# A change to a kernel

A Trainium2 kernel in raw Bass. Each change is traced through the code before it is run; then its result is given, and at the end why.

## The inputs

From the reference program:

~~~python
D_MODEL = 1024
BATCH = 1
SEQ = 128
DEPTH = 1
DEC_BATCH = 1
DEC_SEQ = 2048
PAST_LEN = 128
GRID_W = 64
N_DIR = 2
D_MIX = D_MODEL
NORM_EPS = 1e-6
D_LRU = D_MIX // 4
LRU_BLOCKS = 4
LRU_BW = D_LRU // LRU_BLOCKS
CONV_W = 4
LRU_C = 8.0
D_RW = 3 * D_MIX // 8
RW_HD = 64
RW_HEADS = D_RW // RW_HD
RW_R_W = 64
RW_R_A = 64
RW_R_G = 128
RW_GN_EPS = 64e-5
D_GLA = D_MIX - D_LRU - D_RW
GLA_HEADS = 4
GLA_DV = D_GLA // GLA_HEADS
GLA_DK = GLA_DV // 2
D_GLA_K = GLA_HEADS * GLA_DK
GLA_R = 16
GLA_TAU = 16.0
GLA_CHUNK = 64
RW_COLS = 3 * D_RW + 2 * RW_R_W + 2 * RW_R_A + RW_R_G
GLA_COLS = 2 * D_GLA_K + 2 * D_GLA + N_DIR * GLA_R
N_IN = 2 * D_LRU + RW_COLS + GLA_COLS
N_EXPERTS = 16
D_EXPERT = 1024
EC_FACTOR = 2
kernel_name = 'hybrid_lru_rwkv7_gla_ec_moe_diffusion_step'
~~~

The reference program's inputs, by name, type and shape:

~~~text
x_prompt: float32 [1, 128, 1024]
x_sample: float32 [1, 2048, 1024]
c: float32 [1, 1024]
state_lru: float32 [1, 1, 2, 256]
state_rwkv: float32 [1, 1, 2, 6, 64, 64]
state_gla: float32 [1, 1, 2, 4, 48, 96]
c_ctx: float32 [1024]
norm1_g: float32 [1, 1024]
norm2_g: float32 [1, 1024]
w_ada: float32 [1, 1024, 6144]
b_ada: float32 [1, 6144]
w_in: float32 [1, 1024, 3232]
lru_conv_w: float32 [1, 4, 256]
lru_conv_b: float32 [1, 256]
lru_wa: float32 [1, 2, 4, 64, 64]
lru_ba: float32 [1, 2, 256]
lru_wx: float32 [1, 2, 4, 64, 64]
lru_bx: float32 [1, 2, 256]
lru_lambda: float32 [1, 2, 256]
rw_mu: float32 [1, 2, 1536]
rw_w0: float32 [1, 2, 384]
rw_w2: float32 [1, 2, 64, 384]
rw_a0: float32 [1, 2, 384]
rw_a2: float32 [1, 2, 64, 384]
rw_g2: float32 [1, 128, 384]
rw_kk: float32 [1, 384]
rw_ka: float32 [1, 384]
rw_rk: float32 [1, 2, 6, 64]
rw_ln_w: float32 [1, 384]
rw_ln_b: float32 [1, 384]
gla_wg2: float32 [1, 2, 16, 192]
gla_bg: float32 [1, 2, 192]
gla_norm_w: float32 [1, 4, 96]
w_out: float32 [1, 1024, 1024]
w_router: float32 [1, 1024, 16]
w_gate: float32 [1, 16, 1024, 1024]
w_up: float32 [1, 16, 1024, 1024]
w_down: float32 [1, 16, 1024, 1024]
final_norm_g: float32 [1024]
~~~

## The kernel

This version passes the check below. Parts that the changes do not touch are left out, as marked.

~~~python
from contextlib import ExitStack
import numpy as np
import concourse.bass as bass
from concourse import mybir
F32 = mybir.dt.float32
F32R = mybir.dt.float32r
U32 = mybir.dt.uint32
ALU = mybir.AluOpType
ACT = mybir.ActivationFunctionType
AX = mybir.AxisListType
P = 128
D = 1024
KD = D // P
T_CTX, T_LAT = 128, 2048
T = T_CTX + T_LAT
# ... lines 16 to 18 left out
BANK = 512
# ... lines 20 to 22 left out
D_RW = RW_HEADS * RW_HD
GLA_HEADS, GLA_DK, GLA_DV = 4, 48, 96
D_GLA = GLA_HEADS * GLA_DV
# ... lines 26 to 31 left out
C = 64
NCH = T // C
NCH_CTX = T_CTX // C
LEVELS = 6
REC = 4 * C
N_EXP, D_EXP = 16, 1024
CAP_LAT, CAP_CTX = 2 * T_LAT // N_EXP, 2 * T_CTX // N_EXP
EPS = 1e-6
TOK_BLOCKS = [(b, min(BANK, T - b)) for b in range(0, T, BANK)]
class Stage:
# ... lines 42 to 50 left out
    def sb(self, name, shape, dt=F32):
        return self.stack.enter_context(self.nc.sbuf_tensor(f"{self.name}_{name}", shape, dt))
    def ps(self, name, shape=(P, BANK)):
        return self.stack.enter_context(self.nc.psum_tensor(f"{self.name}_{name}", list(shape), F32))
    def sem(self, name):
        self.sems[name] = self.nc.alloc_semaphore(name=f"{self.name}_{name}")
        return self.sems[name]
# ... lines 58 to 64 left out
        self.ident, self.g_row = st.sb("ident", [P, P]), st.sb("g", [P, D])
# ... lines 66 to 74 left out
def stage_modulation(nc, parts, c, c_ctx, w_ada, b_ada):
    NB, RING = MOD_FIRST // BANK, 4
    GROUPS, GAP = KD // 2, P // 4
    ROWS = GAP * (GROUPS - 1) + 2
    assert GROUPS == 4
    assert MOD_FIRST == 2 * D and NB == 4
    with Stage(nc, "mod") as st:
# ... lines 82 to 84 left out
        ones, picks = st.sb("ones", [ROWS, 2, P]), st.sb("picks", [ROWS, 2])
        acc, spread = [st.ps(f"acc{u}") for u in range(2)], [st.ps(f"spread{u}") for u in range(4)]
        cvec_in, bias_in, silu_done, ones_done = (st.sem(n) for n in ("cvec_in", "bias_in", "silu_done", "ones_done"))
        w_in = [st.sem(f"w_in{r}") for r in range(RING)]
        half_done, biased, spread_mm = st.sem("half_done"), st.sem("biased"), st.sem("spread_mm")
# ... lines 90 to 95 left out
        with st.block() as block:
# ... lines 97 to 122 left out
            def _(pe):
                def spread_out(b):
# ... lines 125 to 177 left out
        for j, step in enumerate(steps):
# ... lines 179 to 181 left out
    first, last = behind // 2 + 1, tiles // 2
    for at in range(2 * first):
# ... lines 184 to 188 left out
    for at in range(2 * last, tiles + behind):
# ... lines 190 to 206 left out
def project_norm(nc, parts, w_in, hT, vt):
    TILES = T // P
    with Stage(nc, "norm") as st:
        ident, scale_row, shift_row, x, x_in = parts.ident, parts.scale_row, parts.shift_row, parts.x, parts.x_in
# ... lines 211 to 344 left out
GREC = 4 * C
# ... lines 346 to 353 left out
def project_and_prepare(nc, a, hT, mods, proj, lact, mixT, rec, v_rows, decay, gate, bonus, vt, grec):
    NB = len(MIX_BLOCKS)
    UNITS = len(MIX_COLS) * NB
    W = MIX_BLOCKS[0][1]
# ... lines 358 to 383 left out
    with Stage(nc, "mix") as st:
# ... lines 385 to 389 left out
        ps = [st.ps(f"ps{b}") for b in range(4)]
# ... lines 391 to 401 left out
        ident, keep = at(P), at(BANK)
        shared = top
        ones = at(P)
# ... lines 405 to 538 left out
        with st.block() as block:
# ... lines 540 to 967 left out
            def _(act):
# ... lines 969 to 1025 left out
                def gates_out(b):
                    tn = MIX_BLOCKS[b][1]
                    for i in range(HP):
# ... lines 1029 to 1031 left out
                        act.copy(gat[i][:, 0:tn], ps[i][:, 0:tn]).then_inc(gate_out, 1)
# ... lines 1033 to 1048 left out
                def low_rank_out(m, d):
# ... lines 1050 to 1057 left out
                    act.activation(sg[d][:, 0:tn], ps[0][:, 0:tn], ACT.Sigmoid, bias=par[:, i, 4 + d:5 + d]).then_inc(sig_ready, 1)
                    act.wait_ge(a2_mm, 2 * m + d + 1)
                    act.activation(av[d][:, 0:tn], ps[1][:, 0:tn], ACT.Sigmoid, bias=par[:, i, 6 + d:7 + d]).then_inc(a_ready, 1)
                def key_norm_out(m):
# ... lines 1062 to 1067 left out
                    act.activation(rn[:, 0:tn], ps[3][:, 0:tn], ACT.Ln, bias=par[:, 0, 9:10]).then_inc(ln_done, 1)
                    act.wait_ge(ln_done, m + 1)
                    act.activation(rn[:, 0:tn], rn[:, 0:tn], ACT.Exp, scale=-0.5).then_inc(rn_ready, 1)
                def values_out(m):
# ... lines 1072 to 1074 left out
                    act.copy(vts[0:tn, :, :].rearrange("p x c -> p (x c)"), ps[3][0:tn, :]).then_inc(v_out, 1)
# ... lines 1076 to 1082 left out
                def totals(m, d):
# ... lines 1084 to 1089 left out
                    end = 0 if d else C - 1
                    act.copy(total[:, d, 0:tn // C].unsqueeze(2), in_chunks(sg[d][:, 0:tn])[:, :, end:end + 1]).then_inc(tot_done, 1)
                def turn_gd():
                    act.wait_ge(gd_in, 16)
                    act.copy(gd[0:2 * GLA_R, 0:T_CTX], qk_out[0:2 * GLA_R, 0:T_CTX]).then_inc(gd_turned, 1)
                    act.copy(gd[0:2 * GLA_R, T_CTX:T].rearrange("p (c r) -> p c r", r=GRID_H), column_major(qk_out[0:2 * GLA_R, :])).then_inc(gd_turned, 1)
                def gla_keys(x, part):
                    s = GLA_DK ** -0.5 if x % 2 == 0 else 1.0
                    if part == 0:
# ... lines 1099 to 1103 left out
                        act.activation(qk_out[:, 0:T_CTX], qk[:, 0:T_CTX], ACT.Copy, scale=s).then_inc(qk_copied, 1)
                    else:
                        act.activation(qk_out[:, T_CTX:T].rearrange("p (c r) -> p c r", r=GRID_H), column_major(qk), ACT.Copy, scale=s).then_inc(qk_copied, 1)
                def gla_magnitudes(g):
                    j, tn, u = g // GNB, GLA_BLOCKS[g % GNB][1], g % 2
                    act.wait_ge(gpar_in, 16 * 8)
                    for d in range(2):
# ... lines 1111 to 1113 left out
                        act.activation(gab[u][d][:, 0:tn], ps[2 * u + d][:, 0:tn], ACT.Abs, bias=gb[:, d, j:j + 1]).then_inc(absd, 1)
# ... lines 1115 to 1181 left out
            def _(dve):
                def keep_low(ct):
# ... lines 1184 to 1187 left out
                    dve.tensor_tensor(wlo[ct % 2][:, :, 0:width], raw[:, :, 0:width], whi[ct % 2][:, :, 0:width], ALU.subtract).then_inc(low, 1)
# ... lines 1189 to 1204 left out
                def modulation_out(q):
                    dve.wait_ge(mod_mm, q + 1)
                    dve.wait_ge(mod_b_in[q % 2], 16 * (q // 2 + 1))
                    dve.tensor_tensor(mod_row[q % 2][0:2, :], ps[q % 2][0:2, :], mod_row[q % 2][0:2, :], ALU.add).then_inc(mod_done, 1)
                def softplus():
                    e, y, y2, s, neg, pos = (soft_t[:, x, :] for x in (1, 0, 2, 3, 4, 5))
                    k = 0
                    def step(ins):
                        nonlocal k
                        k += 1
                        ins.then_inc(soft, 1)
                        dve.wait_ge(soft, k)
# ... lines 1217 to 1264 left out
                def lru_scan(q):
# ... lines 1266 to 1272 left out
                    if t0:
                        runs = [(0, tn, state if d else hid0[:, t0 - 1:t0])]
                        if d == 0:
                            dve.wait_ge(lru_end, q)
                    else:
                        runs = [(0, T_CTX, 0.0), (T_CTX, tn, carry[:, 0:1] if d else state)]
# ... lines 1279 to 1281 left out
                    if d == 0:
                        last.then_inc(lru_end, 1)
                        if t0 == 0:
                            dve.wait_ge(lru_end, q + 1)
                            dve.tensor_copy(ends[:, 0, i:i + 1], hid0[:, T_CTX - 1:T_CTX]).then_inc(ended, 1)
# ... lines 1287 to 1335 left out
                def sums(m):
# ... lines 1337 to 1342 left out
                    for d in range(2):
                        dve.wait_ge(cum_ready, 2 * m + d + 1)
                        dve.tensor_tensor(ebm[d][:, 0:tn], cum[d][:, 0:tn], sg[d][:, 0:tn], ALU.subtract).then_inc(arg_ready, 1)
                def bonus_value(m):
# ... lines 1347 to 1350 left out
                    dve.tensor_tensor(v, ps[2][:, 0:tn], v, ALU.mult).then_inc(bonus_out, 1)
# ... lines 1352 to 1397 left out
                def gla_bias(g):
                    j, tn, u = g // GNB, GLA_BLOCKS[g % GNB][1], g % 2
                    for d in range(2):
# ... lines 1401 to 1403 left out
                        dve.tensor_scalar(gx[u][d][:, 0:tn], ps[2 * u + d][:, 0:tn], gb[:, d, j:j + 1], 0.0, ALU.add, ALU.min).then_inc(biased, 1)
                def gla_sums(g):
                    tn, u = GLA_BLOCKS[g % GNB][1], g % 2
                    for d in range(2):
                        dve.wait_ge(lnd, 2 * g + d + 1)
                        dve.wait_ge(biased, 2 * g + d + 1)
                        dve.tensor_tensor(gx[u][d][:, 0:tn], gx[u][d][:, 0:tn], gab[u][d][:, 0:tn], ALU.subtract).then_inc(la_done, 1)
# ... lines 1411 to 1416 left out
                for n in range(SLOTS):
# ... lines 1418 to 1456 left out
                    if m is not None:
                        sums(m)
# ... lines 1459 to 1465 left out
                    if n == GLA_AT + 2:
                        zero_gla()
                    g = item(n, GLA_AT + 5, GLA_STEP, GLA_N)
                    if g is not None:
                        gla_sums(g)
                    g = item(n, GLA_AT + 4, GLA_STEP, GLA_N)
                    if g is not None:
                        gla_bias(g)
# ... lines 1474 to 1480 stand in the diff
    NL = LEVELS - 1
    NB = 3
# ... lines 1483 to 1489 stand in the diff
    with Stage(nc, "scn") as st:
        con = st.sb("con", [P, W])
        per_d = 2 * C + LEVELS * C
        later = [con[:, g * per_d:g * per_d + C] for g in range(G)]
        upto = [con[:, g * per_d + C:g * per_d + 2 * C] for g in range(G)]
        m_lev = [con[:, g * per_d + 2 * C:(g + 1) * per_d].rearrange("p (l s) -> p l s", l=LEVELS) for g in range(G)]
        eye = con[:, G * per_d:G * per_d + C]
        plain = [st.sb(f"plain{u}", [P, G * UN, REC]) for u in range(NB)]
        SV = [st.sb(f"SV{u}", [P, G, UN, 2, C]) for u in range(NB)]
        Vc = [st.sb(f"Vc{u}", [P, G, UN, C]) for u in range(NB)]
        LM = [[st.sb(f"LM{g}{u}", [P, UN, LEVELS, C]) for g in range(G)] for u in range(2)]
        Ti, Ui = ([[st.sb(f"{x}{g}{u}", [P, UN, C]) for g in range(G)] for u in range(2)] for x in ("T", "U"))
        Ys, KR, Xs, Sd = ([st.sb(f"{x}{g}", [P, UN, C]) for g in range(G)] for x in ("Ys", "KR", "X", "Sd"))
# ... lines 1503 to 1508 left out
        gcon = st.sb("gcon", [P, WG])
# ... lines 1510 to 1514 left out
        QF, KF = ([st.sb(f"{x}{g}", [P, LEVELS, GN, C]) for g in range(G)] for x in ("QF", "KF"))
# ... lines 1516 to 1520 left out
        bank = [st.ps(f"b{b}") for b in range(8)]
# ... lines 1522 to 1537 left out
        con_in, rec_in, grec_in, plain_in = st.sem("con_in"), rings("rec_in"), rings("grec_in"), rings("plain_in")
# ... lines 1539 to 1550 left out
        att_a, att_b, masked, folded, att_sum, go_mm, go_done, gs_done = (each(n) for n in (
# ... lines 1552 to 1566 left out
        with st.block() as block:
            @block.sync
            def _(sp):
                def load(c):
# ... lines 1571 to 1575 left out
                    for g in range(G):
                        rows = slice(at[g] * C, at[g] * C + C)
                        for j in range(GN):
                            sp.dma_start(grc[u][:, g, j, :].rearrange("p (f t) -> p f t", t=C), grec[j, :, :, rows]).then_inc(grec_in[u], 16)
                    for g in range(G):
                        rows = slice(at[g] * C, at[g] * C + C)
                        sp.dma_start(SV[u][HIGH, g, :, :, :].rearrange("t j h v -> t (j h v)"), v_rows[rows, :]).then_inc(rec_in[u], 16)
                        for h in range(2):
                            sp.dma_start(Vc[u][HALVES[h], g, :, :], v_rows[rows, :].rearrange("t (j h v) -> h t j v", h=2, j=UN)[h]).then_inc(rec_in[u], 16)
                            sp.dma_start(gv[u][HALVES[h], g, :, :], vt[rows, :].rearrange("t (j h x) -> h t j x", h=2, j=GN)[h]).then_inc(grec_in[u], 16)
                def store(c):
                    u, at = c % 2, reached(c)
                    for g in range(G):
                        rows = gla_o[g, at[g] * C:at[g] * C + C, :]
                        sp.wait_ge(con_in, 48)
# ... lines 1591 to 1593 left out
                    for g in range(G):
                        rows = o[g, at[g] * C:at[g] * C + C, :]
                        sp.wait_ge(con_in, 48)
# ... lines 1597 to 1636 left out
            def _(pool):
                pool.wait_ge(con_in, 48)
                def differences(g, c):
# ... lines 1640 to 1649 left out
                    end = C - 1 if g == 0 else 0
                    pool.tensor_tensor(Dd[g][:, LEVELS + 1, :, :], b, b[:, :, end:end + 1].to_broadcast([P, GN, C]), ALU.subtract).then_inc(diffs[g], 1)
                def decayed(g, c):
# ... lines 1653 to 1657 left out
                    pool.tensor_tensor(qe[g][:, :, :], q, f[:, LEVELS, :, :], ALU.mult).then_inc(qk_done[g], 1)
                    pool.tensor_tensor(KF[g][:, :, :, :], k.unsqueeze(1).to_broadcast([P, LEVELS, GN, C]), f[:, 0:LEVELS, :, :], ALU.mult).then_inc(kf_done[g], 1)
                    pool.tensor_tensor(QF[g][:, :, :, :], q.unsqueeze(1).to_broadcast([P, LEVELS, GN, C]), f[:, 0:LEVELS, :, :], ALU.mult).then_inc(qf_done[g], 1)
                def faded(g, c):
# ... lines 1662 to 1667 left out
                    pool.tensor_tensor(Sd[g][:, :, :], Ss[segment(c)][g][:, :, :], total[:, g, :, at:at + 1].to_broadcast([P, UN, C]), ALU.mult).then_inc(s_faded[g], 1)
# ... lines 1669 to 1681 left out
            def _(act):
                act.dma_start(con[:, :], consts_d).then_inc(con_in, 16)
                act.dma_start(gcon[:, :], gla_consts_d[:, 0:WG]).then_inc(con_in, 16)
                act.dma_start(total[:, :, :, :], decay).then_inc(con_in, 16)
                act.wait_ge(con_in, 48)
                def magnitudes(g, c):
# ... lines 1688 to 1690 left out
                    act.activation(Dd[g][:, LEVELS, :, :], grc[u][:, g, :, (2 + g) * C:(3 + g) * C], ACT.Copy).then_inc(slot6[g], 1)
# ... lines 1692 to 1757 left out
            def _(pe):
                pe.wait_ge(con_in, 48)
# ... lines 1760 to 1857 left out
                def old_state_out(g, c):
                    u, S = c % NB, Ss[segment(c)]
                    pe.wait_ge(masked[g], c + 1)
# ... lines 1861 to 1897 left out
                def gla_added(g, c):
                    u = c % NB
                    pe.wait_ge(kT_done[g], c + 1)
                    pe.wait_ge(masked[g], c + 1)
# ... lines 1902 to 1967 left out
            def _(dve):
# ... lines 1969 to 1972 left out
                dve.wait_ge(con_in, 48)
# ... lines 1974 to 2012 left out
                def attention_summed(g, c):
                    n = c + 1
                    dve.wait_ge(masked[g], n)
# ... lines 2016 to 2020 left out
                def gla_state(g, c):
                    dve.wait_ge(go_mm[g], c + 1)
                    end, gS = C - 1 if g == 0 else 0, gSs[segment(c)]
# ... lines 2024 to 2090 left out
class MixParts:
# ... lines 2092 to 2095 left out
        self.ident, self.rw_par, self.gl_par = st.sb("ident", [P, P]), st.sb("rw_par", [P, 2, self.UN]), st.sb("gl_par", [P, self.UN])
# ... lines 2097 to 2105 left out
    def load_params(self, sp):
        ln_w, ln_b, norm_w, _, _, _, w_router, ident_d = self.sources
        sp.dma_start(self.ident[:, :], ident_d).then_inc(self.par_in, 16)
# ... lines 2109 to 2114 left out
    def load_rows(self, sp):
        mods, norm2_g = self.sources[4:6]
        load_modulated_norm(sp, self.rows_in, (self.g_row, self.scale_row, self.shift_row), mods, norm2_g, 4, 3)
        for v in range(2):
            sp.dma_start(self.res_row[:, v, :], mods[v:v + 1, 2 * D:3 * D].to_broadcast([P, D])).then_inc(self.rows_in, 16)
# ... lines 2120 to 2126 left out
def stage_mix_out(nc, parts, rw_o, bonus, gate, gla_o, proj, x_prompt, x_sample, mixT, y, h2, probs_lat, probs_ctx):
# ... lines 2128 to 2136 left out
    with Stage(nc, "out") as st:
        ident, rw_par, gl_par, wr, w_raw = parts.ident, parts.rw_par, parts.gl_par, parts.wr, parts.w_raw
# ... lines 2139 to 2183 left out
        with st.block() as block:
            @block.sync
            def _(sp):
# ... lines 2187 to 2228 left out
                sp.dma_start(probs_lat, pT[:, T_CTX:T]).then_inc(stored, 16)
                sp.dma_start(probs_ctx, pT[:, 0:T_CTX]).then_inc(stored, 16)
# ... lines 2231 to 2255 left out
            def _(pe):
# ... lines 2257 to 2270 left out
                def product(t, u):
# ... lines 2272 to 2274 left out
                    for half in range(2):
                        cols = slice(half * BANK, (half + 1) * BANK)
                        if t:
                            pe.wait_ge(left, 2 * (t - 1) + half + 1)
# ... lines 2279 to 2299 left out
                def turn_probs(t, u):
# ... lines 2301 to 2303 left out
                    pe.transpose(ps_p[0:N_EXP, 0:P], pe_exp[u][:, :], ident[:, :]).then_inc(prob_mm, 1)
                each_slot((2, product), (4, route), (3, turn), (0, turn_heads), (6, turn_probs))
            @block.scalar
            def _(act):
# ... lines 2308 to 2363 left out
                def exponential(t, u):
# ... lines 2365 to 2367 left out
                    act.activation(pe_exp[u][:, :], ps_l[:, 0:N_EXP], ACT.Exp, bias=ss[u][:, 5:6], accum_out=ss[u][:, 6:7]).then_inc(expd, 1)
# ... lines 2369 to 2371 left out
            def _(dve):
                def rw_spread(u, k):
                    return rw_stat[u][:, k, :].unsqueeze(2).to_broadcast([P, RW_HEADS, RW_HD])
                def split_w(q):
                    cols = slice(q * PW, (q + 1) * PW)
                    dve.wait_ge(w_high, q + 1)
                    dve.tensor_tensor(wo[1][:, :, cols], w_raw[q % 2][:, :, :], wo[0][:, :, cols], ALU.subtract).then_inc(w_low, 1)
# ... lines 2379 to 2391 left out
                def residual(t, u):
# ... lines 2393 to 2395 left out
                    for half in range(2):
                        cols = slice(half * BANK, (half + 1) * BANK)
                        dve.wait_ge(mixed, 2 * t + half + 1)
                        dve.tensor_tensor(y1[u][:, cols], ps_o[half][:, :], res_row[:, min(t, 1), cols], ALU.mult).then_inc(left, 1)
                    dve.wait_ge(left, 2 * (t + 1))
                    dve.wait_ge(x_in[u], 16 * (t // 2 + 1))
                    dve.tensor_tensor(y1[u][:, :], y1[u][:, :], x[u][:, :], ALU.add).then_inc(res_done, 1)
                def rw_centre(t, u):
                    rs = rw_stat[u]
                    dve.wait_ge(rw_both[u], 16 * (t // 2 + 1))
                    dve.reduce_sum(rs[:, 0, :], rw_heads(rw_of[u][:, :]), AX.X).then_inc(rw_mean, 1)
# ... lines 2407 to 2411 left out
                    dve.tensor_tensor(rw_heads(rw_cen[u][:, :]), rw_heads(rw_of[u][:, :]), rw_spread(u, 0), ALU.subtract).then_inc(rw_centred, 1)
# ... lines 2413 to 2423 left out
                def variances(t, u):
                    rs, gs = rw_stat[u], gl_stat[u]
                    dve.wait_ge(rw_squared, t + 1)
                    dve.reduce_sum(rs[:, 1, :], rw_heads(rw_ob[u][:, :]), AX.X).then_inc(rw_var, 1)
# ... lines 2428 to 2430 left out
                    dve.reduce_sum(gs[:, 1, :], gl_heads(gl_ob[u][:, :]), AX.X).then_inc(gl_var, 1)
# ... lines 2432 to 2446 left out
                def heads_normed(t, u):
# ... lines 2448 to 2455 left out
                    dve.tensor_tensor(gl_heads(gl_of[u][:, :]), gl_heads(gl_of[u][:, :]), gs[:, 3, :].unsqueeze(2).to_broadcast([P, GLA_HEADS, GLA_DV]), ALU.mult).then_inc(gl_normed, 1)
                def low(t, u):
                    dve.wait_ge(m_high, t + 1)
                    dve.tensor_tensor(m[u][1][:, :, :], m_raw[u][:, :, :], m[u][0][:, :, :], ALU.subtract).then_inc(m_low, 1)
                def top_logit(t, u):
                    dve.wait_ge(logits, t + 1)
                    dve.reduce_max(ss[u][:, 4:5], ps_l[:, 0:N_EXP], AX.X).then_inc(top, 1)
# ... lines 2463 to 2469 left out
                def keep_probs(t, u):
                    dve.wait_ge(prob_mm, t + 1)
                    dve.tensor_copy(pT[:, rows(t)], ps_p[0:N_EXP, 0:P]).then_inc(prob_out, 1)
# ... lines 2473 to 2476 left out
class Parts:
    BLOCKS = [(0, P), (P, P), (CAP_LAT, CAP_CTX)]
# ... lines 2479 to 2482 left out
    def __init__(self, st, w_gate, w_up, w_down):
        assert self.COUNT % self.RAW == 0 and self.COUNT % self.RING == 0
        self.sources = (w_gate, w_up, w_down)
        self.ident = st.sb("ident", [P, P])
        self.rows, self.gates = st.sb("rows_all", [P, 3, N_EXP], U32), st.sb("ctx_gates", [P, N_EXP])
        self.sel = st.sb("sel", [P, N_EXP, 2, 2], U32)
# ... lines 2489 to 2494 left out
        w_gate, w_up, w_down = self.sources
        src, q = (w_down, k - self.GU) if k >= self.GU else ((w_gate, w_up)[k % 2], k // 2)
        return src[0, bass.ds(e, 1)].squeeze(0).rearrange("(k p) n -> p k n", p=P)[:, :, q * self.PW:(q + 1) * self.PW]
    def count(self, e, k, ring):
        return e * (self.COUNT // ring) + k // ring + 1
def stage_route(nc, parts, probs_lat, probs_ctx, con_d, ident_d, sorted_d, picked, c, c_ctx, w_ada, b_ada, mods):
    RUNS, RUN = P // N_EXP, T_LAT // (P // N_EXP)
    assert RUN == CAP_LAT and RUNS == 8
# ... lines 2503 to 2530 stand in the diff
            @block.sync
            def _(sp):
                sp.dma_start(work[:, :], probs_lat.rearrange("e (s t) -> (e s) t", s=RUNS)).then_inc(lat_in, 16)
                sp.dma_start(cwork[:, :], probs_ctx).then_inc(ctx_in, 16)
                sp.dma_start(con[:, :], con_d).then_inc(con_in, 16)
                sp.dma_start(ident[:, :], ident_d).then_inc(con_in, 16)
                sp.dma_start(cvec[:, 0, :], c_ctx.rearrange("(p k) -> p k", k=KD)).then_inc(cvec_in, 16)
                sp.dma_start(cvec[:, 1, :], c[0].rearrange("(p k) -> p k", k=KD)).then_inc(cvec_in, 16)
                sp.dma_start(res[:, :], b_ada[:, MOD_LAST:6 * D].to_broadcast([2, D])).then_inc(res_in, 16)
# ... lines 2540 to 2544 left out
                sp.wait_ge(found, 3 * NL8)
                sp.dma_start(sorted_d, val[:, :]).then_inc(sorted_out, 16)
                sp.wait_ge(sorted_out, 16)
                sp.dma_start(flat(runs), sorted_d.rearrange("(e s) t -> e (s t)", s=RUNS)).then_inc(sorted_in, 16)
                sp.wait_ge(paired, 4)
                sp.dma_start(picked.rearrange("(p t) x -> p (t x)", t=RUN), pair[:, :, :].rearrange("p t x -> p (t x)")).then_inc(picked_out, 16)
                sp.wait_ge(biased, 2)
                sp.dma_start(mods[:, MOD_LAST:6 * D], res[:, :]).then_inc(res_stored, 16)
                sp.wait_ge(res_stored, 16)
            @block.gpsimd
            def _(pool):
                pool.wait_ge(out_done, 6)
                pool.wait_ge(picked_out, 16)
                for e in range(2):
                    pick(pool, parts, picked, e)
            @block.scalar
            def _(act):
                act.wait_ge(cvec_in, 32)
                act.activation(sil[:, :, :], cvec[:, :, :].rearrange("p v k -> p k v"), ACT.Silu).then_inc(silu_done, 1)
                for k in range(parts.EARLY):
                    act.wait_ge(parts.raw_in[k], 16)
                    act.copy(parts.w[k][0][:, :, :], parts.raw[k][:, :, :]).then_inc(parts.hi_done[k], 1)
            @block.vector
            def _(dve):
# ... lines 2569 to 2574 left out
                def pairs():
                    dve.wait_ge(con_in, 32)
                    dve.tensor_copy(rowf[:, :], idx[:, :]).then_inc(paired, 1)
                    dve.wait_ge(paired, 1)
                    dve.tensor_scalar(rowf[:, :], rowf[:, :], first_row, None, ALU.add).then_inc(paired, 1)
                    dve.wait_ge(paired, 2)
                    dve.tensor_copy(pair[:, :, 0], rowf[:, :]).then_inc(paired, 1)
                    dve.tensor_copy(pair[:, :, 1].bitcast(F32), val[:, :]).then_inc(paired, 1)
                def context():
# ... lines 2584 to 2590 stand in the diff
                        nonlocal k
                        k += n
                        dve.wait_ge(merged, k)
                    dve.wait_ge(sorted_in, 16)
                    src, u = runs, 0
                    for lists in (4, 2, 1):
                        dst = half[u][:, 0:lists, :]
                        dve.tensor_tensor(dst, src[:, 0:2 * lists:2, :], src[:, 1:2 * lists:2, ::-1], ALU.max).then_inc(merged, 1)
                        done(1)
                        if lists == 1:
                            break
                        gap = RUN // 2
                        while gap:
                            x, y = (flat(half[v][:, 0:lists, :]).rearrange("p (g o k) -> p g o k", o=2, k=gap) for v in (u, 1 - u))
                            dve.tensor_tensor(y[:, :, 0, :], x[:, :, 0, :], x[:, :, 1, :], ALU.max).then_inc(merged, 1)
                            dve.tensor_tensor(y[:, :, 1, :], x[:, :, 0, :], x[:, :, 1, :], ALU.min).then_inc(merged, 1)
                            done(2)
                            u, gap = 1 - u, gap // 2
# ... lines 2609 to 2641 stand in the diff
                for n in range(NL8):
                    eight(work[:, :], val[:, 8 * n:8 * n + 8], idx[:, 8 * n:8 * n + 8], found, n)
                pairs()
                context()
                dve.wait_ge(res_in, 16)
                for u in range(2):
                    cols = slice(u * BANK, (u + 1) * BANK)
# ... lines 2649 to 2661 stand in the diff
                for u in range(2):
                    pe.wait_ge(w_in[u], 16)
                    for k in range(KD):
                        mm = pe.matmul(ps_m[u][0:2, :], sil[:, k, :], w[u][:, k, :], start=k == 0, stop=k == KD - 1)
                    mm.then_inc(product, 1)
# ... lines 2667 to 2676 stand in the diff
                                in_offset=bass.IndirectOffsetOnAxis(ap=parts.rows[0:P, b, e:e + 1], axis=0)).then_inc(parts.sel_in[e % 2], 16)
def stage_experts(nc, parts, h2, y, mods, picked, final_g, y_prompt, y_sample):
    blocks = parts.BLOCKS
    N_SLOT = CAP_LAT + CAP_CTX
    KE = D_EXP // P
    GU, PARTS, RAW, RING = parts.GU, parts.COUNT, parts.RAW, parts.RING
    part_source, part_count = parts.source, parts.count
    ident, rows_all, ctx_gates, sel, raw, w = parts.ident, parts.rows, parts.gates, parts.sel, parts.raw, parts.w
    raw_in, hi_done, lo_done, used, sel_in = parts.raw_in, parts.hi_done, parts.lo_done, parts.used, parts.sel_in
    assert KD == KE
    TILES, HELD = T // P, 9
    E1, E2 = N_EXP - 2, N_EXP - 1
    LATE1, LATE2 = TILES, TILES + len(blocks)
    BATCHES = ((0, 4), (4, HELD), (HELD, TILES), (LATE1, LATE2), (LATE2, LATE2 + len(blocks)))
    with Stage(nc, "moe") as st:
# ... lines 2692 to 2696 left out
        ps_g, ps_u, ps_o, ps_t = ([st.ps(f"{n}{b}") for b in range(2)] for n in ("g", "u", "o", "t"))
# ... lines 2698 to 2713 left out
        def late(which, b):
            n, x = blocks[b][1], len(blocks) * which + b
# ... lines 2716 to 2726 left out
        with st.block() as block:
            @block.sync
            def _(sp):
                for v in range(2):
                    sp.dma_start(res_row[:, v, :], mods[v:v + 1, 5 * D:6 * D].to_broadcast([P, D])).then_inc(par_in, 16)
                def body(e, more):
                    for k in range(PARTS):
# ... lines 2734 to 2737 left out
                        if k == 0 and is_expert(e, E1):
                            sp.dma_start(f_row[:, :], final_g.unsqueeze(0).to_broadcast([P, D])).then_inc(f_row_in, 16)
# ... lines 2740 to 2877 left out
            def _(act):
# ... lines 2879 to 2891 left out
                def square_late(which, b):
                    n, at = blocks[b][1], (LATE1, LATE2)[which] + b
                    act.wait_ge(f_squared, at)
                    if which:
                        act.wait_ge(f_added, len(blocks) + b + 1)
# ... lines 2897 to 2966 left out
            def _(dve):
                def split(e, k):
                    dve.wait_ge(hi_done[k % RING], part_count(e, k, RING))
                    dve.tensor_tensor(w[k % RING][1][:, :, :], raw[k % RAW][:, :, :], w[k % RING][0][:, :, :], ALU.subtract).then_inc(lo_done[k % RING], 1)
                def x_low(e, k):
                    dve.wait_ge(x_hi[k % 2], KD // 2 * e + k // 2 + 1)
                    dve.tensor_tensor(xT[1][:, k, :], ps_g[k % 2][:, 0:N_SLOT], xT[0][:, k, :], ALU.subtract).then_inc(x_lo[k % 2], 1)
                def scale(e, i):
# ... lines 2975 to 2977 left out
                    if i == 0 and is_expert(e, E2):
                        dve.wait_ge(turned, KD * N_EXP)
# ... lines 2980 to 3007 left out
                def output_rows():
                    for u in range(2):
                        dve.wait_ge(sel_in[u], 32 * N_EXP // 2)
                    dve.tensor_copy(out_rowf[:, :, :], sel[:, E1:N_EXP, :, 0]).then_inc(out_indexed, 1)
                    dve.wait_ge(out_indexed, 1)
                    dve.tensor_scalar(out_rowf[:, :, :], out_rowf[:, :, :], float(-T_CTX), None, ALU.add).then_inc(out_indexed, 1)
# ... lines 3014 to 3053 left out
                def body(e, more):
                    for q in range(GU // 2):
# ... lines 3056 to 3066 left out
                        for f in (2 * q, 2 * q + 1):
                            dve.wait_ge(hid_hi, KE * e + f + 1)
                            dve.tensor_tensor(hid[1][:, f, :], act_in[:, f % 2, :], hid[0][:, f, :], ALU.subtract).then_inc(hid_lo, 1)
# ... lines 3070 to 3084 left out
                scale(N_EXP - 1, KD - 1)
                for u in range(2):
                    dve.wait_ge(scaled[u], KD // 2 * N_EXP)
                for b in range(len(blocks)):
                    add_late(b, KD - 2, KD)
                inverse_roots(3)
                for b in range(len(blocks)):
# ... lines 3092 to 3094 left out
                for b in range(len(blocks)):
                    norm_late(1, b)
def build_program(nc, a):
    def scratch(name, shape, dt=F32):
        return nc.dram_tensor(name, list(shape), dt, kind="Internal").ap()
    mods, proj, mixT = scratch("mods", (2, 6 * D)), scratch("proj", (N_IN, T)), scratch("mixT", (D, T))
    rec, gate, bonus = scratch("rec", (2, P, NCH, D_RW // P, REC)), scratch("gate", (D_RW, T)), scratch("bonus", (D_RW, T))
    decay = scratch("decay", (P, 2, D_RW // P, NCH))
    o_rw, o_gla = scratch("o_rw", (2, T, D_RW)), scratch("o_gla", (2, T, D_GLA))
    v_rows, lact = scratch("v_rows", (T, D_RW)), scratch("lact", (2, P, T))
    vt, grec = scratch("vt", (T, D_GLA)), scratch("grec", (GLA_HEADS // 2, P, GREC // C, T))
    y, h2 = scratch("y", (T, D)), scratch("h2", (T, D))
    probs_lat, probs_ctx, sorted_d = scratch("probs_lat", (N_EXP, T_LAT)), scratch("probs_ctx", (N_EXP, T_CTX)), scratch("sorted", (P, CAP_LAT))
    picked = scratch("picked", (P * CAP_LAT, 2), U32)
    stage_mixers(nc, a, mods, proj, lact, mixT, rec, v_rows, decay, gate, bonus, vt, grec)
# ... lines 3110 to 3116 stand in the diff
        stage_route(nc, parts, probs_lat, probs_ctx, a["gla_con"][:, 2 * (LEVELS + 1) * C:], a["ident"], sorted_d, picked,
                    a["c"], a["c_ctx"], a["w_ada"], a["b_ada"], mods)
        stage_experts(nc, parts, h2, y, mods, picked, a["final_norm_g"], a["y_prompt"], a["y_sample"])
_OUTS = [("y_prompt", (1, T_CTX, D)), ("y_sample", (1, T_LAT, D)), ("new_lru", (1, 1, 2, D_LRU)),
         ("new_rwkv", (1, 1, 2, RW_HEADS, RW_HD, RW_HD)), ("new_gla", (1, 1, 2, GLA_HEADS, GLA_DK, GLA_DV))]
def kernel(**inputs):
    import concourse.bacc as _bacc
    from concourse.bass_utils import run_bass_kernel_spmd as _run
    nc = _bacc.Bacc("TRN2", target_bir_lowering=False, num_devices=1)
    constants = {"ident": np.eye(P, dtype=np.float32), "rwkv_con": rwkv_constants(), "gla_con": gla_constants(),
                 "head_ones": np.kron(np.eye(2), np.ones((RW_HD, RW_HD))).astype(np.float32)}
    arrays, aps = {}, {}
    for name, value in {**inputs, **constants}.items():
        value = np.ascontiguousarray(value)
        arrays[f"in_{name}"] = value
        aps[name] = nc.dram_tensor(f"in_{name}", value.shape, mybir.dt.from_np(value.dtype), kind="ExternalInput").ap()
    for name, shape in _OUTS:
        aps[name] = nc.dram_tensor(f"out_{name}", list(shape), F32, kind="ExternalOutput").ap()
# ... lines 3135 to 3137 left out
~~~

## The check

Each version is built for the chip and then run in the instruction-level simulator with its race detector on. The run must end, and the outputs must be finite and agree with the reference within bounds. A version can fail by a data race, a semaphore race, a deadlock, NaN or inf, wrong values, a read of memory that it has not written, or a refusal by the build. The simulator fills memory that was never written with NaN and refuses most reads of bytes that still belong to an earlier tile.

## Change 1, to the kernel above

~~~diff
--- before.py
+++ after.py
@@ -1474,7 +1474,10 @@
 def gla_constants():
     parts = [np.concatenate([m, m], 0) for d in range(2) for m in [j.T for j in joins(d)] + [np.eye(C)]]
     p = np.arange(P)[:, None]
-    places = [np.tile(np.arange(CAP_LAT), (P, 1)), T_CTX + CAP_LAT * (p % (T_LAT // CAP_LAT)), T_LAT * p]
+    q, runs = p.T, T_LAT // CAP_LAT
+    same = p // runs == q // runs
+    places = [np.tile(np.arange(CAP_LAT), (P, 1)), T_CTX + CAP_LAT * (p % runs), p // runs == np.arange(N_EXP),
+              same & (p <= q), same & (p < q), same] + [T_LAT * np.arange(N_EXP) + b * P + p for b in range(2)]
     return np.concatenate(parts + places, 1).astype(np.float32)
 def stage_scans(nc, parts, rec, decay, v_rows, consts_d, state_in, new_state, o, grec, vt, gla_consts_d, gla_state_in, gla_new_state, gla_o):
     G, UN, GN = 2, 3, 2
@@ -1483,7 +1486,7 @@
     W = rwkv_constants().shape[1]
     NS = LEVELS + 2
     NA = LEVELS + 1
-    WG = gla_constants().shape[1]
+    WG = 2 * (LEVELS + 1) * C
     CA = 4
     HALVES = (slice(0, 64), slice(64, 128))
     LOW, HIGH = HALVES
@@ -2503,28 +2506,32 @@
     NC8, NL8 = CAP_CTX // 8, CAP_LAT // 8
     with Stage(nc, "rte") as st:
         ident, gT, rT, blocks = parts.ident, parts.gates, parts.rows, parts.BLOCKS
-        con = st.sb("con", [P, RUN + 2])
+        con = st.sb("con", [P, RUN + 1 + N_EXP + 3 * P + 2 * N_EXP])
         work, val, rowf = st.sb("work", [P, RUN]), st.sb("val", [P, RUN]), st.sb("rowf", [P, RUN])
         idx, pair = st.sb("idx", [P, RUN], U32), st.sb("pair", [P, RUN, 2], U32)
         cwork, cval, cidx = st.sb("cwork", [N_EXP, T_CTX]), st.sb("cval", [N_EXP, CAP_CTX]), st.sb("cidx", [N_EXP, CAP_CTX], U32)
-        runs, mask = st.sb("runs", [N_EXP, RUNS, RUN]), st.sb("mask", [N_EXP, RUNS, RUN])
+        runs, mask = st.sb("runs", [N_EXP, RUNS, RUN]), st.sb("mask", [P, 2, RUN])
         half = [st.sb(f"half{x}", [N_EXP, RUNS // 2, RUN]) for x in range(2)]
-        at = st.sb("at", [N_EXP, CAP_LAT + CAP_CTX])
-        step_at = st.sb("step_at", [N_EXP, RUNS, RUN])
-        ones, above, equal, above_to, equal_to, end, begin, skip = (st.sb(n, [N_EXP, RUNS]) for n in (
-            "ones", "above", "equal", "above_to", "equal_to", "end", "begin", "skip"))
-        least, left = st.sb("least", [N_EXP, 1]), st.sb("left", [N_EXP, 1])
+        at_ctx, spread = st.sb("at_ctx", [N_EXP, CAP_CTX]), st.sb("spread", [N_EXP, P])
+        least, of_run, limit = st.sb("least", [N_EXP, 1]), st.sb("of_run", [P, N_EXP]), st.sb("limit", [P, 1])
+        count, left, bounds, skip = st.sb("count", [P, 2]), st.sb("left", [P, 1]), st.sb("bounds", [P, 2]), st.sb("skip", [P, 1])
+        step_at, row_at = st.sb("step_at", [P, RUN]), st.sb("row_at", [P, 2 * N_EXP])
         cvec, sil = st.sb("cvec", [P, 2, KD]), st.sb("sil", [P, KD, 2])
         w = [st.sb(f"w{u}", [P, KD, BANK]) for u in range(2)]
         res = st.sb("res", [2, D])
         ps_g, ps_r, ps_m = st.ps("g"), st.ps("r"), [st.ps(f"m{u}") for u in range(2)]
-        lat_in, con_in, ctx_in, found, cfound, paired, sorted_out, sorted_in, picked_out, merged, counted, placed = (st.sem(n) for n in (
-            "lat_in", "con_in", "ctx_in", "found", "cfound", "paired", "sorted_out", "sorted_in", "picked_out", "merged", "counted", "placed"))
-        turned_g, turned_r, out_done, summed = (st.sem(n) for n in ("turned_g", "turned_r", "out_done", "summed"))
+        ps_x, ps_c, ps_k = st.ps("x"), st.ps("c"), st.ps("k")
+        lat_in, con_in, ctx_in, found, cfound, paired, sorted_out, sorted_in, picked_out, merged = (st.sem(n) for n in (
+            "lat_in", "con_in", "ctx_in", "found", "cfound", "paired", "sorted_out", "sorted_in", "picked_out", "merged"))
+        spread_out, spread_mm, limited, masked, counted, counts_mm, bounded, stepped, placed_ctx, rowed = (st.sem(n) for n in (
+            "spread_out", "spread_mm", "limited", "masked", "counted", "counts_mm", "bounded", "stepped", "placed_ctx", "rowed"))
+        turned_g, turned_c, steps_mm, out_done = (st.sem(n) for n in ("turned_g", "turned_c", "steps_mm", "out_done"))
         cvec_in, res_in, silu_done, product, biased, res_stored = (st.sem(n) for n in (
             "cvec_in", "res_in", "silu_done", "product", "biased", "res_stored"))
         w_in = st.sem2("w_in")
-        order, first_row, first_at = con[:, 0:RUN], con[:, RUN:RUN + 1], con[:, RUN + 1:RUN + 2]
+        order, first_row, of_expert = con[:, 0:RUN], con[:, RUN:RUN + 1], con[:, RUN + 1:RUN + 1 + N_EXP]
+        up_to, below, same = (con[:, RUN + 1 + N_EXP + x * P:RUN + 1 + N_EXP + (x + 1) * P] for x in range(3))
+        first_rows = con[:, RUN + 1 + N_EXP + 3 * P:]
         def flat(ap):
             return ap.rearrange("p s t -> p (s t)")
         with st.block() as block:
@@ -2584,7 +2591,7 @@
                     dve.wait_ge(ctx_in, 16)
                     for n in range(NC8):
                         eight(cwork[:, :], cval[:, 8 * n:8 * n + 8], cidx[:, 8 * n:8 * n + 8], cfound, n)
-                    dve.tensor_copy(at[:, CAP_LAT:], cidx[:, :]).then_inc(placed, 1)
+                    dve.tensor_copy(at_ctx[:, :], cidx[:, :]).then_inc(placed_ctx, 1)
                 def merge():
                     k = 0
                     def done(n):
@@ -2609,33 +2616,26 @@
                         src, u = half[u], 1 - u
                     dve.tensor_reduce(least[:, :], half[u][:, 0, :], AX.X, ALU.min).then_inc(merged, 1)
                     done(1)
+                def limits():
+                    dve.tensor_copy(spread[:, :], least[:, 0:1].to_broadcast([N_EXP, P])).then_inc(spread_out, 1)
+                    dve.wait_ge(spread_mm, 1)
+                    dve.tensor_tensor(of_run[:, :], ps_x[:, 0:N_EXP], of_expert, ALU.mult).then_inc(limited, 1)
+                    dve.wait_ge(limited, 1)
+                    dve.reduce_sum(limit[:, :], of_run[:, :], AX.X).then_inc(limited, 1)
+                    dve.wait_ge(limited, 2)
                 def places():
-                    k = 0
-                    def step(ins):
-                        nonlocal k
-                        k += 1
-                        ins.then_inc(counted, 1)
-                        dve.wait_ge(counted, k)
-                    step(dve.memset(ones[:, :], 1.0))
-                    step(dve.memset(begin[:, :], 0.0))
-                    for op, count, to in ((ALU.is_gt, above, above_to), (ALU.is_equal, equal, equal_to)):
-                        step(dve.tensor_scalar(flat(mask), flat(runs), least[:, 0:1], None, op))
-                        step(dve.tensor_reduce(count[:, :], mask[:, :, :], AX.X, ALU.add))
-                        step(dve.tensor_tensor_scan(to[:, :], ones[:, :], count[:, :], 0.0, ALU.mult, ALU.add))
-                    step(dve.tensor_scalar(left[:, :], above_to[:, RUNS - 1:RUNS], -1.0, float(CAP_LAT), ALU.mult, ALU.add))
-                    step(dve.scalar_tensor_tensor(end[:, :], equal_to[:, :], left[:, 0:1], above_to[:, :], ALU.min, ALU.add))
-                    step(dve.tensor_copy(begin[:, 1:RUNS], end[:, 0:RUNS - 1]))
-                    step(dve.scalar_tensor_tensor(skip[:, :], begin[:, :], float(RUN), end[:, :], ALU.add, ALU.subtract))
-                    dve.wait_ge(con_in, 32)
-                    slots = order[0:N_EXP, :]
-                    dve.tensor_scalar(step_at[:, RUNS - 1, :], slots, first_at[0:N_EXP, :], None, ALU.add).then_inc(counted, 1)
-                    for s in range(RUNS - 1):
-                        dve.tensor_scalar(step_at[:, s, :], slots, end[:, s:s + 1], skip[:, s:s + 1], ALU.is_ge, ALU.mult).then_inc(counted, 1)
-                    dve.wait_ge(counted, k + RUNS)
-                    for n in (4, 2):
-                        dve.tensor_tensor(step_at[:, 0:n, :], step_at[:, 0:n, :], step_at[:, n:2 * n, :], ALU.add).then_inc(summed, 1)
-                        dve.wait_ge(summed, 3 - n // 2)
-                    dve.tensor_tensor(at[:, 0:CAP_LAT], step_at[:, 0, :], step_at[:, 1, :], ALU.add).then_inc(placed, 1)
+                    for x, op in enumerate((ALU.is_gt, ALU.is_equal)):
+                        dve.tensor_scalar(mask[:, x, :], val[:, :], limit[:, 0:1], None, op).then_inc(masked, 1)
+                    dve.wait_ge(masked, 2)
+                    dve.tensor_reduce(count[:, :], mask[:, :, :], AX.X, ALU.add).then_inc(counted, 1)
+                    dve.wait_ge(counts_mm, 1)
+                    dve.tensor_scalar(left[:, :], ps_c[:, 4:5], -1.0, float(CAP_LAT), ALU.mult, ALU.add).then_inc(bounded, 1)
+                    dve.wait_ge(bounded, 1)
+                    dve.scalar_tensor_tensor(bounds[:, :], ps_c[:, 1:4:2], left[:, 0:1], ps_c[:, 0:3:2], ALU.min, ALU.add).then_inc(bounded, 1)
+                    dve.wait_ge(bounded, 2)
+                    dve.scalar_tensor_tensor(skip[:, :], bounds[:, 1:2], float(RUN), bounds[:, 0:1], ALU.add, ALU.subtract).then_inc(bounded, 1)
+                    dve.wait_ge(bounded, 3)
+                    dve.tensor_scalar(step_at[:, :], order, bounds[:, 0:1], skip[:, 0:1], ALU.is_ge, ALU.mult).then_inc(stepped, 1)
                 dve.memset(gT[:, :], 0.0).then_inc(out_done, 1)
                 dve.memset(rT[:, 2, :], 0).then_inc(out_done, 1)
                 dve.wait_ge(lat_in, 16)
@@ -2649,13 +2649,17 @@
                     dve.wait_ge(product, u + 1)
                     dve.tensor_tensor(res[:, cols], ps_m[u][0:2, :], res[:, cols], ALU.add).then_inc(biased, 1)
                 merge()
-                places()
                 dve.wait_ge(out_done, 2)
                 dve.wait_ge(turned_g, 1)
                 dve.tensor_copy(gT[0:CAP_CTX, :], ps_g[0:CAP_CTX, 0:N_EXP]).then_inc(out_done, 1)
-                dve.wait_ge(turned_r, 1)
-                for b, (s0, n) in enumerate(blocks):
-                    dve.tensor_copy(rT[0:n, b, :], ps_r[0:n, b * N_EXP:(b + 1) * N_EXP]).then_inc(out_done, 1)
+                dve.wait_ge(turned_c, 1)
+                dve.tensor_copy(rT[0:CAP_CTX, 2, :], ps_r[0:CAP_CTX, 0:N_EXP]).then_inc(out_done, 1)
+                limits()
+                places()
+                dve.wait_ge(steps_mm, 1)
+                dve.tensor_tensor(row_at[:, :], ps_k[:, 0:2 * N_EXP], first_rows, ALU.add).then_inc(rowed, 1)
+                dve.wait_ge(rowed, 1)
+                dve.tensor_copy(rT[:, 0:2, :], row_at[:, :].rearrange("p (b e) -> p b e", b=2)).then_inc(out_done, 1)
             @block.tensor
             def _(pe):
                 pe.wait_ge(silu_done, 1)
@@ -2667,10 +2671,18 @@
                 pe.wait_ge(con_in, 32)
                 pe.wait_ge(cfound, 3 * NC8)
                 pe.transpose(ps_g[0:CAP_CTX, 0:N_EXP], cval[:, :], ident[0:N_EXP, 0:N_EXP]).then_inc(turned_g, 1)
-                pe.wait_ge(placed, 2)
-                for b, (s0, n) in enumerate(blocks):
-                    mm = pe.transpose(ps_r[0:n, b * N_EXP:(b + 1) * N_EXP], at[:, s0:s0 + n], ident[0:N_EXP, 0:N_EXP])
-                mm.then_inc(turned_r, 1)
+                pe.wait_ge(placed_ctx, 1)
+                pe.transpose(ps_r[0:CAP_CTX, 0:N_EXP], at_ctx[:, :], ident[0:N_EXP, 0:N_EXP]).then_inc(turned_c, 1)
+                pe.wait_ge(spread_out, 1)
+                pe.transpose(ps_x[:, 0:N_EXP], spread[:, :], ident[0:N_EXP, 0:N_EXP]).then_inc(spread_mm, 1)
+                pe.wait_ge(counted, 1)
+                for x, sums in enumerate((up_to, below, same)):
+                    mm = pe.matmul(ps_c[:, 2 * x:2 * x + 2], sums, count[:, :], start=True, stop=True)
+                mm.then_inc(counts_mm, 1)
+                pe.wait_ge(stepped, 1)
+                for b in range(2):
+                    mm = pe.matmul(ps_k[:, b * N_EXP:(b + 1) * N_EXP], step_at[:, b * P:(b + 1) * P], of_expert, start=True, stop=True)
+                mm.then_inc(steps_mm, 1)
 def pick(pool, parts, picked, e):
     for b in range(2):
         pool.indirect_dma_start(out=parts.sel[0:P, e, b, :], out_offset=None, in_=picked,
@@ -3110,7 +3122,7 @@
     with Stage(nc, "mixp") as st:
         parts = MixParts(st, a["rw_ln_w"], a["rw_ln_b"], a["gla_norm_w"], a["w_out"], mods, a["norm2_g"], a["w_router"], a["ident"])
         stage_scans(nc, parts, rec, decay, v_rows, a["rwkv_con"], a["state_rwkv"], a["new_rwkv"], o_rw,
-                    grec, vt, a["gla_con"], a["state_gla"], a["new_gla"], o_gla)
+                    grec, vt, a["gla_con"][:, 0:2 * (LEVELS + 1) * C], a["state_gla"], a["new_gla"], o_gla)
         stage_mix_out(nc, parts, o_rw, bonus, gate, o_gla, proj, a["x_prompt"], a["x_sample"], mixT, y, h2, probs_lat, probs_ctx)
     with Stage(nc, "exp") as st:
         parts = Parts(st, a["w_gate"], a["w_up"], a["w_down"])
~~~

### Trace

1. Inventory, in diff order.
- `gla_constants`: `places` grows to eight arrays.
- `stage_scans`: `WG` becomes `2 * (LEVELS + 1) * C`.
- `stage_route` allocations: `con` widened; `mask` is now [P, 2, RUN]; new `at_ctx`, `spread`, `of_run`, `limit`, `count`, `bounds`, `row_at`; new banks `ps_x`, `ps_c`, `ps_k`; new semaphores; new slices of `con`.
- `context`: copies into `at_ctx` and increments `placed_ctx`.
- Vector: new `limits`, rewritten `places`, and a new tail writing `rT`.
- Tensor: two transposes, then three matmuls into `ps_c` and two into `ps_k`.
- `build_program`: slices `gla_con` for the scans.

2. Do the constant widths agree? The places are 256 + 1 + 16 + 3·128 + 2·16 = 689 columns. `con` is RUN + 1 + 16 + 384 + 32 = 689. With six joins per direction, the leading part is 2·7·64 = 896 columns, and the route slice starts at `2 * (LEVELS + 1) * C` = 896. The scans slice has 896 columns and `WG` = 896. The body of `joins` is left out, but the unchanged route slice already used this start. `order` takes columns 0:256, `first_row` 256, `of_expert` 257:273, the three masks 273:657 and `first_rows` 657:689. These match the concatenation order.

3. Banks: g, r, m0, m1, x, c and k are seven of eight. The printed lines of `Parts` show no PSUM. SBUF growth per partition is about 1.7 KiB for `con`, 1 KiB for `row_at`, `of_run`, `spread` and the like, offset by `mask` falling from 8 KiB to 2 KiB and `step_at` from 8 KiB to 1 KiB. Space shrinks overall.

4. The old `places` held `dve.wait_ge(con_in, 32)`, which is gone. Are `of_expert` and `order` read too early? `pairs()` runs earlier on the same queue with `dve.wait_ge(con_in, 32)`. Both increments of 16 are needed for 32, so that line covers the later reads. The tensor queue has its own `pe.wait_ge(con_in, 32)`.

5. Limits. `least` is finished by `done(1)`. `spread` [16, 128] is filled, `spread_out` reaches 1, and the transpose makes `ps_x[p, e] = least[e]`. Multiplying by `of_expert` and summing leaves the limit of expert p // 8. The chain `spread_mm` 1, `limited` 1, `limited` 2 orders every read.

6. Counts. `masked` reaches 2 before the reduction. `count` [P, 2] holds above and equal; `counted` 1 releases the tensor engine. For `up_to`, row k and column m hold same-expert and k ≤ m, so out[m] is the inclusive prefix in columns 0:2. `below` fills columns 2:4 and `same` fills 4:6. Each `start=True` clears bits, not data, and no group accumulates further, so sharing the bank is harmless.

7. Bounds. `left` = 256 − column 4. `bounds[0]` should be min(col 1, left) + col 0, the end; `bounds[1]` should be min(col 3, left) + col 2, the begin. `skip` = begin + 256 − end. For run 7 the end is 256, so `is_ge` never holds and it contributes 0. For a slot in run s, the sum over earlier runs is 256·s − begin, which with `first_rows` gives the right sorted row. The arithmetic is right on paper.

8. Are the operands of that instruction legal? `dve.scalar_tensor_tensor(bounds[:, :], ps_c[:, 1:4:2], left[:, 0:1], ps_c[:, 0:3:2], ALU.min, ALU.add)` has two tensor inputs in PSUM. The Trainium skill's PSUM page says a VectorE instruction may take at most one, and that the chip reads the second as zeros with no error. That is a real fault: the above-limit counts vanish. The skill does not say that the builder refuses it, so a build refusal is only possible.

9. Tail. `stepped` 1 releases two matmuls; lhsT is `step_at[:, b*P:(b+1)*P]` [128, 128] and the moving operand is `of_expert` [128, 16], giving [slot, expert]. Columns 0:32 are read after `steps_mm` 1. `rowed` 1 orders `row_at`. The copy to `rT[:, 0:2, :]` views [P, 2, 16], matching sizes.

10. Tensor order against Vector order: `turned_g`, `turned_c`, `spread_mm`, `counts_mm`, `steps_mm` are produced in the order Vector awaits them. `placed_ctx` comes from `context()`, before `merge()`. No cycle appears between these two engines.

11. `out_done` consumers: the unchanged Pool block starts with `pool.wait_ge(out_done, 6)`. Old increments are memset `gT` 1, memset `rT` 2, copy `gT` 3, and three copies in the `blocks` loop, reaching 6. New increments are memset `gT` 1, memset `rT` 2, copy `gT` 3, copy `rT[0:CAP_CTX, 2, :]` 4, and the single copy of `rT[:, 0:2, :]` 5. Blocks 0 and 1 are now one instruction.

12. Could another increment supply the sixth? The left-out lines 2569 to 2574 hold the unchanged `eight` helper's place; if they had added to `out_done`, the old total would have exceeded the six that exactly fits the printed lines. No hunk covers the Pool block, which lies between the hunk ending at old line 2530 and the one starting at 2584. The wait stays at 6 while the semaphore stops at 5. Pool never issues `pick`, and the block never ends.

13. Weighing. The missing sixth increment stops Pool on every schedule, before any output of the experts stage exists. The two-PSUM-input instruction would give wrong rows, but those values are never used past the stopped Pool; its remaining risk is a refusal at build time. The forecast is a hang at `pool.wait_ge(out_done, 6)`.

Verdict before the run: it deadlocks (chance of passing: 3 in 100).

### Result

The version was refused by the build.

~~~text
AssertionError: scalar_tensor_tensor: in0 and in1 cannot both be in PSUM; an instruction reads at most one non-scalar input from PSUM (copy one to SBUF first)
  line 3129, in build_program: stage_route(nc, parts, probs_lat, probs_ctx, a["gla_con"][:, 2 * (LEVELS + 1) * C:], a["ident"], sorted_d, picked,
  line 2574, in stage_route: @block.vector
  line 2658, in _: places()
  line 2634, in places: dve.scalar_tensor_tensor(bounds[:, :], ps_c[:, 1:4:2], left[:, 0:1], ps_c[:, 0:3:2], ALU.min, ALU.add).then_inc(bounded, 1)
~~~

## Trying a fix

Step 8 found it: `in0` and `in1`, `ps_c[:, 1:4:2]` and `ps_c[:, 0:3:2]`, both lie in PSUM. An SBUF copy after `counts_mm` supplies legal operands. Steps 11 and 12 found the hidden hang: five increments of `out_done` against Pool's wait for 6, so the wait becomes 5.

~~~diff
--- before.py
+++ after.py
@@ -2517,4 +2517,5 @@
         count, left, bounds, skip = st.sb("count", [P, 2]), st.sb("left", [P, 1]), st.sb("bounds", [P, 2]), st.sb("skip", [P, 1])
         step_at, row_at = st.sb("step_at", [P, RUN]), st.sb("row_at", [P, 2 * N_EXP])
+        totals = st.sb("totals", [P, 6])
         cvec, sil = st.sb("cvec", [P, 2, KD]), st.sb("sil", [P, KD, 2])
         w = [st.sb(f"w{u}", [P, KD, BANK]) for u in range(2)]
@@ -2561,5 +2562,5 @@
             @block.gpsimd
             def _(pool):
-                pool.wait_ge(out_done, 6)
+                pool.wait_ge(out_done, 5)
                 pool.wait_ge(picked_out, 16)
                 for e in range(2):
@@ -2630,10 +2631,12 @@
                     dve.tensor_reduce(count[:, :], mask[:, :, :], AX.X, ALU.add).then_inc(counted, 1)
                     dve.wait_ge(counts_mm, 1)
-                    dve.tensor_scalar(left[:, :], ps_c[:, 4:5], -1.0, float(CAP_LAT), ALU.mult, ALU.add).then_inc(bounded, 1)
+                    dve.tensor_copy(totals[:, :], ps_c[:, 0:6]).then_inc(bounded, 1)
                     dve.wait_ge(bounded, 1)
-                    dve.scalar_tensor_tensor(bounds[:, :], ps_c[:, 1:4:2], left[:, 0:1], ps_c[:, 0:3:2], ALU.min, ALU.add).then_inc(bounded, 1)
+                    dve.tensor_scalar(left[:, :], totals[:, 4:5], -1.0, float(CAP_LAT), ALU.mult, ALU.add).then_inc(bounded, 1)
                     dve.wait_ge(bounded, 2)
+                    dve.scalar_tensor_tensor(bounds[:, :], totals[:, 1:4:2], left[:, 0:1], totals[:, 0:3:2], ALU.min, ALU.add).then_inc(bounded, 1)
+                    dve.wait_ge(bounded, 3)
                     dve.scalar_tensor_tensor(skip[:, :], bounds[:, 1:2], float(RUN), bounds[:, 0:1], ALU.add, ALU.subtract).then_inc(bounded, 1)
-                    dve.wait_ge(bounded, 3)
+                    dve.wait_ge(bounded, 4)
                     dve.tensor_scalar(step_at[:, :], order, bounds[:, 0:1], skip[:, 0:1], ALU.is_ge, ALU.mult).then_inc(stepped, 1)
                 dve.memset(gT[:, :], 0.0).then_inc(out_done, 1)
~~~

The six sums reach SBUF in one copy, and the waits on `bounded` from 1 to 4 order every later read. Pool's wait for 5 counts both memsets and all three copies, so `pick` still follows every write of `rT`. The new tile adds 24 bytes per partition, well below the space that the change freed. The remaining risk is a fault in the new matmuls or a left-out line that the refusal hid. Chance of passing: 87 in 100.

The patched version passed the check.

The run confirms that both mends together pass the build and the check; the patched version was not run on a chip, and neither mend was run alone. The patch cures both faults and keeps the change's method and values. It gives up one thing: `left` now waits for the copy, though its lone read of `ps_c[:, 4:5]` was legal. The printed lines show no other place to mend.

## Why change 1 failed

A VectorE instruction may take at most one tensor input from PSUM, by the Trainium skill's PSUM page; a pointer scalar such as `left` does not count, and the build enforces the limit here. Before the change `places()` computed its bounds from SBUF tiles alone.

A wait may not ask for more increments than are issued. The old loop over `blocks` gave three, which filled Pool's count.

The trace in hindsight. Step 8 found the pair and cited the rule, but called a build refusal "only possible". Step 13 then ranked a stopped Pool first and named a refusal at build time only as a remaining risk. It did not weigh that a refusal would come before any hang: an illegal operand is in the text of one instruction and can be refused while the kernel is built, whereas a wait that falls short stops the kernel only when it runs. The operand fault should have led the ranking.

Steps 11 and 12 counted a second fault correctly in the printed lines. Step 12's argument does not settle the left-out lines 2569 to 2574, since a wait for at least 6 also passes on a larger total. No run showed that hang: the build stopped first, and the patched version mends the wait along with the operands.

The column widths of step 2, the seven banks of step 3 and the prefix arithmetic of steps 6 and 7 recount correctly.

To carry over. When a change feeds matmul results straight into a Vector instruction with two tensor inputs, check that at most one of them is in PSUM. Rank such an operand fault above a semaphore shortfall, since the build can refuse it before any wait is executed.
